# Overlapping the tail of both attention output projections with the start of the feed-forward product

A Trainium2 kernel in Tile, reviewed for correctness before it was run.

## The reference

~~~python
import jax, jax.numpy as jnp
from jax import lax
import numpy as np
D_MODEL = 1024
BATCH = 1
SEQ = 512
DEPTH = 2
GRID_W = 64
HEAD_DIM = 64
Q_BLOCK = 128
ROPE_THETA = 10000.0
EPS = 1e-6
A_HEADS = 8
A_KV_HEADS = 2
B_HEADS = 8
B_Q_RANK = 384
B_KV_RANK = 256
B_NOPE = 64
B_ROPE = 32
B_V = 64
C_HEADS = 16
C_WIN_ROWS = 8
C_WIN_COLS = 16
D_FF = 4 * D_MODEL
A_Q = A_HEADS * HEAD_DIM
A_KV = A_KV_HEADS * HEAD_DIM
EVEN_SPLITS = (A_Q, A_Q + A_KV, A_Q + 2 * A_KV, A_Q + 2 * A_KV + B_Q_RANK,
               A_Q + 2 * A_KV + B_Q_RANK + B_KV_RANK)
EVEN_IN = A_Q + 2 * A_KV + B_Q_RANK + B_KV_RANK + B_ROPE
MIX_WIDTH = A_HEADS * HEAD_DIM + B_HEADS * B_V
C_WIDTH = C_HEADS * HEAD_DIM
N_EVEN = (DEPTH + 1) // 2
N_ODD = DEPTH // 2
kernel_name = "hybrid_gqa_mla_natten_encoder"
def rmsnorm(x, g):
    xf = x.astype(jnp.float32)
    y = xf * lax.rsqrt(jnp.mean(xf * xf, axis=-1, keepdims=True) + EPS)
    return (y * g.astype(jnp.float32)).astype(x.dtype)
def rope_1d(x, pos):
    d = x.shape[-1]
    inv = ROPE_THETA ** (-jnp.arange(0, d, 2, dtype=jnp.float32) / d)
    ang = pos[:, None] * inv[None, :]
    cos = jnp.cos(ang)[:, None, :].astype(x.dtype)
    sin = jnp.sin(ang)[:, None, :].astype(x.dtype)
    x1, x2 = jnp.split(x, 2, axis=-1)
    return jnp.concatenate([x1 * cos - x2 * sin, x2 * cos + x1 * sin], axis=-1)
def axial_rope(x, row, col):
    xr, xc = jnp.split(x, 2, axis=-1)
    return jnp.concatenate([rope_1d(xr, row), rope_1d(xc, col)], axis=-1)
def block_attention(q, k, v, scale):
    b, s, hq, d = q.shape
    hkv = k.shape[2]
    g = hq // hkv
    nblk = s // Q_BLOCK
    qb = q.reshape(b, nblk, Q_BLOCK, hkv, g, d).transpose(1, 0, 3, 4, 2, 5)
    kt = k.transpose(0, 2, 1, 3)
    vt = v.transpose(0, 2, 1, 3)
    def one(qblk):
        sc = jnp.einsum('bkgqd,bksd->bkgqs', qblk, kt).astype(jnp.float32) * scale
        p = jax.nn.softmax(sc, axis=-1).astype(vt.dtype)
        return jnp.einsum('bkgqs,bksd->bkgqd', p, vt)
    o = lax.map(one, qb)
    return o.transpose(1, 0, 4, 2, 3, 5).reshape(b, s, hq, -1)
def hybrid_attention(h, w_in, a_q_norm, a_k_norm, b_q_norm, b_w_uq, b_kv_norm, b_w_ukv,
                     w_out, row, col):
    b, s, _ = h.shape
    z = h @ w_in
    qa, ka, va, cq, ckv, kr = jnp.split(z, EVEN_SPLITS, axis=-1)
    qa = axial_rope(rmsnorm(qa.reshape(b, s, A_HEADS, HEAD_DIM), a_q_norm), row, col)
    ka = axial_rope(rmsnorm(ka.reshape(b, s, A_KV_HEADS, HEAD_DIM), a_k_norm), row, col)
    va = va.reshape(b, s, A_KV_HEADS, HEAD_DIM)
    oa = block_attention(qa, ka, va, HEAD_DIM ** -0.5)
    qb = (rmsnorm(cq, b_q_norm) @ b_w_uq).reshape(b, s, B_HEADS, B_NOPE + B_ROPE)
    q_nope, q_rope = jnp.split(qb, (B_NOPE,), axis=-1)
    q_rope = axial_rope(q_rope, row, col)
    kvb = (rmsnorm(ckv, b_kv_norm) @ b_w_ukv).reshape(b, s, B_HEADS, B_NOPE + B_V)
    k_nope, vb = jnp.split(kvb, (B_NOPE,), axis=-1)
    k_rope = axial_rope(kr[:, :, None, :], row, col)
    q_full = jnp.concatenate([q_nope, q_rope], axis=-1)
    k_full = jnp.concatenate([k_nope, jnp.broadcast_to(k_rope, (b, s, B_HEADS, B_ROPE))], axis=-1)
    ob = block_attention(q_full, k_full, vb, (B_NOPE + B_ROPE) ** -0.5)
    mixed = jnp.concatenate([oa.reshape(b, s, -1), ob.reshape(b, s, -1)], axis=-1)
    return mixed @ w_out
def neighbourhood_attention(h, w_qkv, rpb, w_out):
    b, s, _ = h.shape
    rows = s // GRID_W
    wr = min(C_WIN_ROWS, rows)
    wc = C_WIN_COLS
    nblk = s // Q_BLOCK
    q, k, v = jnp.split(h @ w_qkv, 3, axis=-1)
    q = q.reshape(b, s, C_HEADS, HEAD_DIM).transpose(0, 2, 1, 3)
    k = k.reshape(b, s, C_HEADS, HEAD_DIM).transpose(0, 2, 1, 3)
    v = v.reshape(b, s, C_HEADS, HEAD_DIM).transpose(0, 2, 1, 3)
    t = jnp.arange(s, dtype=jnp.int32)
    qr, qc = t // GRID_W, t % GRID_W
    rs = jnp.clip(qr - wr // 2, 0, rows - wr)
    cs = jnp.clip(qc - wc // 2, 0, GRID_W - wc)
    kr = rs[:, None, None] + jnp.arange(wr, dtype=jnp.int32)[None, :, None]
    kc = cs[:, None, None] + jnp.arange(wc, dtype=jnp.int32)[None, None, :]
    idx = (kr * GRID_W + kc).reshape(s, wr * wc)
    ridx = jnp.broadcast_to(kr - qr[:, None, None] + (C_WIN_ROWS - 1), (s, wr, wc)).reshape(s, -1)
    cidx = jnp.broadcast_to(kc - qc[:, None, None] + (C_WIN_COLS - 1), (s, wr, wc)).reshape(s, -1)
    qbk = q.reshape(b, C_HEADS, nblk, Q_BLOCK, HEAD_DIM).transpose(2, 0, 1, 3, 4)
    blk = lambda a: a.reshape(nblk, Q_BLOCK, -1)
    scale = HEAD_DIM ** -0.5
    def one(args):
        qblk, iblk, rblk, cblk = args
        kg = jnp.take(k, iblk, axis=2)
        vg = jnp.take(v, iblk, axis=2)
        bias = rpb[:, rblk, cblk].astype(jnp.float32)
        sc = jnp.einsum('bhqd,bhqkd->bhqk', qblk, kg).astype(jnp.float32) * scale + bias[None]
        p = jax.nn.softmax(sc, axis=-1).astype(vg.dtype)
        return jnp.einsum('bhqk,bhqkd->bhqd', p, vg)
    o = lax.map(one, (qbk, blk(idx), blk(ridx), blk(cidx)))
    o = o.transpose(1, 0, 3, 2, 4).reshape(b, s, C_WIDTH)
    return o @ w_out
def sq_relu_mlp(h, w_up, w_down):
    u = jax.nn.relu(h @ w_up)
    return (u * u) @ w_down
def setup_inputs(seed: int = 0) -> dict:
    key = jax.random.key(seed)
    ks = jax.random.split(key, 20)
    def w(k, shape, fan_in):
        return jax.random.normal(k, shape, jnp.float32) * (fan_in ** -0.5)
    def gain(k, shape):
        return 1.0 + 0.05 * jax.random.normal(k, shape, jnp.float32)
    return {
        "x": jax.random.normal(ks[0], (BATCH, SEQ, D_MODEL), jnp.float32),
        "norm_mix": gain(ks[1], (DEPTH, D_MODEL)),
        "ev_w_in": w(ks[2], (N_EVEN, D_MODEL, EVEN_IN), D_MODEL),
        "ev_a_q_norm": gain(ks[3], (N_EVEN, HEAD_DIM)),
        "ev_a_k_norm": gain(ks[4], (N_EVEN, HEAD_DIM)),
        "ev_b_q_norm": gain(ks[5], (N_EVEN, B_Q_RANK)),
        "ev_b_w_uq": w(ks[6], (N_EVEN, B_Q_RANK, B_HEADS * (B_NOPE + B_ROPE)), B_Q_RANK),
        "ev_b_kv_norm": gain(ks[7], (N_EVEN, B_KV_RANK)),
        "ev_b_w_ukv": w(ks[8], (N_EVEN, B_KV_RANK, B_HEADS * (B_NOPE + B_V)), B_KV_RANK),
        "ev_w_out": w(ks[9], (N_EVEN, MIX_WIDTH, D_MODEL), MIX_WIDTH),
        "od_w_qkv": w(ks[10], (N_ODD, D_MODEL, 3 * C_WIDTH), D_MODEL),
        "od_rpb": 0.1 * jax.random.normal(ks[11], (N_ODD, C_HEADS, 2 * C_WIN_ROWS - 1, 2 * C_WIN_COLS - 1), jnp.float32),
        "od_w_out": w(ks[12], (N_ODD, C_WIDTH, D_MODEL), C_WIDTH),
        "norm_ffn": gain(ks[13], (DEPTH, D_MODEL)),
        "ffn_w_up": w(ks[14], (DEPTH, D_MODEL, D_FF), D_MODEL),
        "ffn_w_down": w(ks[15], (DEPTH, D_FF, D_MODEL), D_FF),
        "final_norm": gain(ks[16], (D_MODEL,)),
    }
def reference(x, norm_mix, ev_w_in, ev_a_q_norm, ev_a_k_norm, ev_b_q_norm, ev_b_w_uq,
              ev_b_kv_norm, ev_b_w_ukv, ev_w_out, od_w_qkv, od_rpb, od_w_out,
              norm_ffn, ffn_w_up, ffn_w_down, final_norm):
    s = x.shape[1]
    t = jnp.arange(s, dtype=jnp.int32)
    row = (t // GRID_W).astype(jnp.float32)
    col = (t % GRID_W).astype(jnp.float32)
    h = x
    for layer in range(DEPTH):
        i = layer // 2
        hn = rmsnorm(h, norm_mix[layer])
        if layer % 2 == 0:
            h = h + hybrid_attention(hn, ev_w_in[i], ev_a_q_norm[i], ev_a_k_norm[i],
                                     ev_b_q_norm[i], ev_b_w_uq[i], ev_b_kv_norm[i],
                                     ev_b_w_ukv[i], ev_w_out[i], row, col)
        else:
            h = h + neighbourhood_attention(hn, od_w_qkv[i], od_rpb[i], od_w_out[i])
        h = h + sq_relu_mlp(rmsnorm(h, norm_ffn[layer]), ffn_w_up[layer], ffn_w_down[layer])
    return rmsnorm(h, final_norm)
_drawn_inputs = setup_inputs
def setup_inputs(seed=0):
    import zlib
    import numpy as np
    out = dict(_drawn_inputs(seed))
    spreads = {}
    factors = {'norm_mix': 3.628,
     'ev_a_q_norm': 8.0,
     'ev_a_k_norm': 8.0,
     'ev_b_q_norm': 8.0,
     'ev_b_kv_norm': 8.0,
     'od_rpb': 7.032}
    for name, (base, spread) in spreads.items():
        noise = np.random.default_rng([zlib.crc32(name.encode()), seed]).standard_normal(out[name].shape)
        drawn = base * np.exp(spread * noise) if base else spread * noise
        out[name] = __import__('jax').numpy.asarray(drawn.astype(out[name].dtype))
    for name, factor in factors.items():
        out[name] = (out[name] * factor).astype(out[name].dtype)
    return out
~~~

## The kernel before

This version passed the check below.

Parts that the change does not touch are left out, as marked.

~~~python
import math
from contextlib import ExitStack
import concourse.bass as bass
import concourse.tile as tile
from concourse import mybir
from concourse._compat import with_exitstack
F32 = mybir.dt.float32
F32R = mybir.dt.float32r
I32 = mybir.dt.int32
AF = mybir.ActivationFunctionType
ALU = mybir.AluOpType
AX = mybir.AxisListType
PSUM = bass.MemoryType.PSUM
S = 512
D = 1024
P = 128
KD = D // P
FF = 4 * D
EPS = 1e-6
NEG = -1e30
NSLOT = 32
ROWS = 8
COLS = 64
C_ID, C_I1, C_I2, C_ROPE = 0, 128, 178, 182
N_CST = C_ROPE + 4 * S
# ... lines 26 to 28 left out
def encoder_kernel(ctx: ExitStack, tc: tile.TileContext, ins, out, dbg=None):
    nc = tc.nc
    PE, ACT, DVE, POOL, SP = nc.tensor, nc.scalar, nc.vector, nc.gpsimd, nc.sync
    big = ctx.enter_context(tc.tile_pool(name="big", bufs=1))
    wp = ctx.enter_context(tc.tile_pool(name="wp", bufs=3))
    scp = ctx.enter_context(tc.tile_pool(name="scp", bufs=6))
    pp = ctx.enter_context(tc.tile_pool(name="pp", bufs=5))
    tp = ctx.enter_context(tc.tile_pool(name="tp", bufs=6))
    ps = ctx.enter_context(tc.tile_pool(name="ps", bufs=1, space=PSUM))
    dr = ctx.enter_context(tc.tile_pool(name="dr", bufs=1, space=bass.MemoryType.DRAM))
# ... lines 39 to 49 left out
    class Slot:
        def __init__(self, dt=F32R):
            self.i = take()[0]
            self.t = big.tile([P, 1024], dt, tag=f"a{self.i}", name=nm("a"))
# ... lines 54 to 57 left out
    def bank(tag, bufs):
        return ps.tile([P, 512], F32, tag=tag, bufs=bufs, name=nm(tag))
    def mmb():
        return bank("mm", 3)
    def sbk():
        return bank("s", 2)
    def stb():
        return bank("t", 2)
    def ob():
        return bank("o", 1)
    def scratch(dt=F32):
        return scp.tile([P, 512], dt, tag="sc", name=nm("sc"))
    def tiny(n, dt=F32):
        return tp.tile([P, n], dt, tag=f"ti{n}", name=nm("ti"))
# ... lines 72 to 80 left out
    def spare_p(dt):
        return pp.tile([P, 512], dt, tag="p", name=nm("p"))
    def spare_b(dt):
        return scp.tile([P, 2, 256], dt, tag="bias", bufs=2, name=nm("bias")).rearrange("p a b -> p (a b)")
    def keep(shape, dt, name):
        return big.tile(shape, dt, tag=name, name=name)
# ... lines 87 to 122 left out
    def gmix(l, k):
        return gT[:, 8 * l + k : 8 * l + k + 1]
    def gffn(l, k):
        return gT[:, 16 + 8 * l + k : 17 + 8 * l + k]
    def gfin(k):
# ... lines 128 to 150 left out
    def chunk(parts, nk, ncol, heads=None, eng=None, first=False):
        raw = wp.tile([P, 1024], F32, tag="raw", bufs=4, name=nm("raw"))
# ... lines 153 to 161 left out
        hi = wp.tile([P, 1024], F32R, tag="whi", name=nm("whi"))
        lo_ = wp.tile([P, 1024], F32R, tag="wlo", bufs=4, name=nm("wlo"))
# ... lines 164 to 188 left out
    def summed_chunk(parts, nk, ncol, heads=None, eng=None):
        raw = wp.tile([P, 1024], F32, tag="raw", bufs=4, name=nm("raw"))
# ... lines 191 to 199 left out
        lo_ = wp.tile([P, 1024], F32R, tag="wlo", bufs=4, name=nm("wlo"))
# ... lines 201 to 204 left out
        hi = wp.tile([P, 1024], F32R, tag="whi", name=nm("whi"))
# ... lines 206 to 210 left out
    AHEAD, SUM, LOAD = 2, 3, 5
# ... lines 212 to 266 left out
    SEVEN = [(0, 0), (2, 2), (4, 5), (3, 3), (5, 4), (6, 1), (1, 6)]
    DST = [(0, 0), (1, 1), (1, 0), (2, 1), (2, 0), (3, 1), (3, 0)]
    reserve = [3]
    def seven_chunk(w, k0, c0, eng=None):
        slot = Slot(F32) if len(free) > reserve[0] else None
        raw = slot.t if slot else wp.tile([P, 1024], F32, tag="raw", bufs=4, name=nm("raw"))
# ... lines 273 to 281 left out
        hi = wp.tile([P, 1024], F32R, tag="whi", name=nm("whi"))
        lo = wp.tile([P, 1024], F32R, tag="wlo", bufs=4, name=nm("wlo"))
# ... lines 284 to 288 left out
    class Seven:
# ... lines 290 to 295 left out
        def at(self, kp, b):
            q = self.number(kp, b)
            return self.slots[q // 2].t.rearrange("p (q z n) -> p q z n", q=2, z=2)[:, q % 2]
        def sums(self, kp, raw, eng=POOL, held=lambda z: z):
            t = scratch() if eng is DVE else Slot(F32)
            self.raw[kp] = raw, t
# ... lines 302 to 377 left out
        def plan(self, w, c0, pairs=None):
            return [plan(w, pairs[kp] if pairs else 2 * kp, c0, DVE if pairs and c0 and kp in (2, 5) else None,
                         make=seven_chunk)
                    for kp in range(self.np)]
        def run(self, ids, evac):
            bk = group(4)
            for kp in range(self.np):
                yield from self.part(ids, kp, bk)
            self.join(bk, evac)
        def part(self, ids, kp, bk, order=range(7)):
            hi, lo = weights(ids[kp])
            for n in order:
# ... lines 390 to 396 left out
                yield 0.355
        def join(self, bk, evac):
            half = lambda b, z: b[:, 256 * z : 256 * z + 256]
            w_ = Slot(F32)
# ... lines 401 to 409 left out
    flip = [0]
    def group(n):
        flip[0] ^= 1
        if flip[0]:
            return [sbk(), stb(), stb(), ob()][:n]
        return [mmb(), mmb(), mmb(), sbk()][:n]
    MM3 = 0.69
    def product(w, k0, xk, cols, evac, banks=None, kstep=2, stride=None, eng=None, order=None, nk=None, make=None):
        nk = nk or len(xk)
        runs = []
# ... lines 420 to 453 left out
        return run()
    def product8(w, first, U, evac, eng=None):
        nk = len(U)
        ids = [plan([(0, D, rows(w, k, 1))], 1, D, None, eng, make=chunk if n < 2 else summed_chunk)
# ... lines 458 to 487 left out
    def three(n):
        return [mmb() for _ in range(n)]
    def tiles(c0, n):
        return [(c0 + o, min(P, n - o)) for o in range(0, n, P)]
    def dense(w, xk, col0, ncols, evac, k0=0):
        for _ in product(w, k0, xk, tiles(col0, ncols), evac):
            pass
# ... lines 495 to 515 left out
    def mm3(o, wh, wl, xh, xl, first, last):
        PE.matmul(o, wh, xh, start=first, stop=False)
        PE.matmul(o, wh, xl, start=False, stop=False)
        PE.matmul(o, wl, xh, start=False, stop=last)
    def split_g(src, g, dst):
        ACT.activation(dst[:, 0, :], src, AF.Copy, scale=g)
        soon(lambda: DVE.scalar_tensor_tensor(dst[:, 1, :], src, g, f32(dst[:, 0, :]), op0=ALU.mult,
                                              op1=ALU.subtract))
    def sumsq_acc(k, acc, eng=None):
        sq = acc if k == 0 else scratch()
        ACT.activation(sq, hT[:, k, :], AF.Square)
        if k:
            (eng or POOL).tensor_tensor(acc, acc, sq, op=ALU.add)
    def compact_r(acc, b=None):
        b = b or stb()
        for i in range(4):
# ... lines 532 to 538 left out
    X = [Slot() for _ in range(KD)]
    acc = pp.tile([P, S], F32, tag="p", name=nm("acc"))
# ... lines 541 to 567 left out
    XP = [s_.pair() for s_ in X]
# ... lines 569 to 600 left out
    QA = []
# ... lines 602 to 617 left out
    QS = [Slot(F32) for _ in range(2)]
# ... lines 619 to 661 left out
    KA = [Slot() for _ in range(2)]
    VA = Slot()
# ... lines 664 to 730 left out
    W = {}
# ... lines 732 to 813 left out
    QKV = [dict(Q=[], K=[], V=[]) for _ in range(2)]
    def projB(g, last):
        Q, K, V = (QKV[g][z] for z in "QKV")
# ... lines 817 to 819 left out
        def q_part():
            CQ = [s_.pair() for s_ in cqS]
            banks = three(3)
            for m in (2, 0, 1):
# ... lines 824 to 833 left out
                else:
# ... lines 835 to 837 left out
                    SP.dma_start(f32(qb[0:64, :, :]), f32(qa[64:128, :, :]))
                    for e, q in enumerate((qa, qb)):
                        j = 2 * m + e
                        SP.dma_start(f32(q[64:96, :, :]), f32(stg.pair()[32 * j : 32 * j + 32, :, :]))
# ... lines 842 to 845 left out
        def k_part():
            CK = [s_.pair() for s_ in ckS]
# ... lines 848 to 865 left out
        def v_part():
            CK = [s_.pair() for s_ in ckS]
            sB = hold["sB"]
            hi, lo = weights(iv)
            for ip in range(2):
                b = mmb()
                V.append(Slot())
                v = V[ip].t.rearrange("p (i h e) -> p i h e", i=2, h=4)
                for ii in range(2):
                    i = 2 * ip + ii
                    ts = slice(i * P, (i + 1) * P)
                    o = b[:, 256 * ii : 256 * ii + 256]
                    for k in range(2):
                        wh, wl = hi[:, k, 256:512], lo[:, k, 256:512]
                        PE.matmul(o, CK[k][:, 0, ts], wh, start=k == 0 and ii == 0, stop=False, skip_group_check=True)
                        PE.matmul(o, CK[k][:, 0, ts], wl, start=False, stop=False, skip_group_check=True)
                        PE.matmul(o, CK[k][:, 1, ts], wh, start=False, stop=k == 1, skip_group_check=True)
                    yield 0.71
                for ii in range(2):
                    i = 2 * ip + ii
                    src = b[:, 256 * ii : 256 * ii + 256].rearrange("p (h e) -> p h e", h=4)
                    ACT.activation(v[:, ii, :, 0:64], src, AF.Copy, scale=sB[:, i, 1:2])
                    DVE.scalar_tensor_tensor(v[:, ii, :, 64:128], src, sB[:, i, 1:2], f32(v[:, ii, :, 0:64]),
                                             op0=ALU.mult, op1=ALU.subtract)
            if last:
                for s_ in ckS:
                    s_.free()
        fill.add(f"q{g}", q_part())
        fill.add(f"k{g}", k_part())
        fill.add(f"v{g}", v_part())
    w_out = ins["ev_w_out"][0]
    def out_proj(w, k0, ok, cols, name):
        def ev(j, b):
            m = cols[j]
            DVE.tensor_tensor(hT[:, m, :], hT[:, m, :], b, op=ALU.add)
        gen = product(w, k0, ok, [(P * m, P) for m in cols], ev, three if name else None)
        if name:
            return name, gen
        for _ in gen:
            pass
    O = []
    folded = [0]
    def fold(o, e):
        at = folded[0] // 2 % 8
        folded[0] += 1
        kp = at // 2 - 2
        if at == 4 and e == 0:
            hold["o7"] = Seven(4)
        if e == 0 and at < 4:
            hold["pair"] = scratch()
        elif e == 0:
            if at % 2 == 0:
                hold["raw", kp] = Slot(F32), scratch()
            hold["pair"] = hold["raw", kp][0].t[:, S * (at % 2) : S * (at % 2) + S]
        a, c, pair = 64 * e, scratch(), hold["pair"]
        ACT.activation(c[0:64, :], o[64:128, :], AF.Copy)
        def add():
            DVE.tensor_tensor(pair[a : a + 64, :], o[0:64, :], c[0:64, :], op=ALU.add)
            if e and at < 4:
                O.append(Slot())
                soon_a(lambda o=O[-1]: split(pair, o.pair()))
            elif e:
                hold["o7"].tile(kp, at % 2, *hold["raw", kp])
        soon(add)
    def out_seven(w):
        two = [(2 * c, 2 * c + 1) for c in range(2)]
        ids = {}
        for ms in two:
            for kp in range(2):
                for m in ms:
                    ids[m, kp] = plan(w, 4 + 2 * kp, 256 * m, make=seven_chunk)
        def run():
            x7 = hold["o7"]
            for ms in two:
                bk = {m: group(4) for m in ms}
                for kp in range(2):
                    for m in ms:
                        for _ in x7.part([ids[m, z] for z in range(2)], kp, bk[m], (0, 3, 1, 5, 4, 2, 6) if kp else range(7)):
                            yield 0.355
                        if kp:
                            def evac(w_):
                                h2 = hT[:, 2 * m : 2 * m + 2, :]
                                DVE.tensor_tensor(h2, h2, w_.t.rearrange("p (z n) -> p z n", z=2), op=ALU.add)
                            x7.join(bk[m], evac)
            x7.free()
        return run()
    def fixed_order():
        return tc.manual_schedule(engines={mybir.EngineType.PE, mybir.EngineType.Activation, mybir.EngineType.DVE,
                                           mybir.EngineType.Pool})
    def attend(heads, step):
        late_t, late_v = [], []
        def transpose(h, i, p):
            if i % 2 == 0:
                h["pt"] = Slot(), Slot()
            h3, l3 = (s_.t.rearrange("p (k q) -> p k q", k=4)[:, :, (i % 2) * P : (i % 2 + 1) * P] for s_ in h["pt"])
            tb = stb()
            for k in range(4):
                PE.transpose(tb[:, k * P : (k + 1) * P], p[:, k * P : (k + 1) * P], ident)
            t3 = tb.rearrange("p (k q) -> p k q", k=4)
            ACT.activation(h3, t3, AF.Copy)
            DVE.tensor_tensor(l3, t3, f32(h3), op=ALU.subtract)
            if i % 2:
                late_v.append((h, i // 2, h["pt"]))
        def values(h, half, pt):
            if half == 0:
                h["o"] = ob()
            o = h["o"]
            for k in range(4):
                for n, m in enumerate(pt):
                    PE.matmul(o[:, 256 * half : 256 * half + 256], h["vlhs"](k), m.t[:, 256 * k : 256 * k + 256],
                              start=k == 0 and n == 0, stop=k == 3 and n == 1, skip_group_check=True)
            for s_ in pt:
                s_.free()
# ... lines 979 to 981 left out
        def scores(h, i):
            s = sbk()
            pl = h["passes"](i)
            for n, (lh, rh) in enumerate(pl):
                PE.matmul(s, lh, rh, start=n == 0, stop=n == len(pl) - 1)
            h["done"](i)
            t = tiny(4)
            p = pp.tile([P, 512], F32, tag="p", name=nm("p"))
# ... lines 990 to 995 left out
        for h in heads:
            for i in range(4):
                ripe = list(late_v)
                p = scores(h, i)
                if len(late_t) == 3:
                    transpose(*late_t.pop(0))
                late_t.append((h, i, p))
                if ripe:
                    values(*late_v.pop(0))
                step(h, i)
        for x in late_t:
            transpose(*x)
            while late_v:
                values(*late_v.pop(0))
            fill.run(1.5)
    def heads_A():
        for h in range(8):
            t, e, kv = h // 2, h % 2, h // 4
            if e == 0 and t < 3:
                rope_q(t + 1)
            q, k = QA[t].pair(), KA[kv].pair()
            def done(i, t=t, e=e):
                if e == 1 and t < 3 and i == 0:
                    sum_q(t + 1)
                if i == 3 and e:
                    QA[t].free()
                    if t % 2:
# ... lines 1023 to 1026 left out
    def heads_B(g):
        fill.until(f"v{g}")
        Q, K, V = (QKV[g][z] for z in "QKV")
# ... lines 1030 to 1047 left out
    def all_heads():
        yield from heads_A()
        projB(1, True)
        yield from heads_B(0)
        yield from heads_B(1)
    count = [0]
    def step(h, i):
        n = count[0]
        count[0] += 1
        if n == 0:
            hold["stq"] = stb()
# ... lines 1059 to 1066 left out
        if n == 35:
# ... lines 1068 to 1071 left out
            fill.add(*out_proj(w_out, 0, ok, [6, 7], "out"))
            hold["out7"] = out_seven(w_out)
        fill.run(1.5)
    others = product(w_in, 0, XP, tiles(128, 384), lambda j, b: ev_q(j + 1, b), lambda n: [sbk(), sbk(), ob()])
    first_z = product(w_in, 0, XP, tiles(768, 384), ev_cq, three)
    fill.add("z", first_z)
    fill.add("z", product(w_in, 0, XP, tiles(1152, 256), ev_ckv, three, eng=POOL))
    fill.add("z", rotary_key())
    fill.add("z", latents())
    projB(0, False)
    def opening():
        for k in range(6):
# ... lines 1084 to 1091 left out
            else:
# ... lines 1093 to 1095 left out
                use_w(k, 2)
            if k + 4 < KD:
                load_w(k + 4)
            if k + 3 < KD:
                split_w(k + 3)
            if k == 3:
# ... lines 1102 to 1116 left out
        ACT.activation(kg, banks[0], AF.Copy, scale=gT[:, 46:47])
        DVE.tensor_copy(r0, compact_r(acc, sbk()))
        DVE.tensor_tensor(r0sq, r0, r0, op=ALU.mult)
        last_rows(2)
# ... lines 1121 to 1124 left out
        q0 = first_q()
        next(q0)
        va = ev_va(banks[1])
        for n, _ in enumerate(others):
            if n == 0:
                next(va)
                DVE.stream_shuffle(sh, kg, sw16)
                DVE.tensor_tensor(kg, kg, cosA, op=ALU.mult)
# ... lines 1133 to 1138 left out
                stat(hold["sq0"], 1, 2, ind1(0)[:, 0:4], st, 4)
            elif n == 5:
                rs = scales(st, 4, "rsA", 0, 2)
                ka = keys(krot, rs[:, :, 2:4])
                next(ka)
            elif n == 7:
                next(va)
            elif n == 13:
                next(ka)
                next(q0)
                next(ka)
            elif n == 14:
                next(va)
                next(q0)
        for _ in range(3):
            next(first_z)
    with fixed_order():
        opening()
    for s_ in xq:
        s_.free()
    gs.free()
    attend(all_heads(), step)
    fill.until("out")
    flip[0] = 1
    for _ in hold["out7"]:
        pass
    for s_ in O:
        s_.free()
    O.clear()
    SIZES = (6, 8, 16, 2), (6, 8, 14, 4)
    def first_product(l):
        w = ins["ffn_w_up"][l]
        X = [Slot() for _ in range(KD)]
        acc = pp.tile([P, S], F32, tag="p", name=nm("acc"))
        for k in range(KD):
            split_g(hT[:, k, :], gffn(l, k), X[k].pair())
            sumsq_acc(k, acc, DVE if l or k > 4 else POOL)
        xp = [s_.pair() for s_ in X]
        U, R = [], []
        rb = keep([P, S], F32, "rb")
        state = dict(c=SIZES[l][0], ids=None, plain=False, split=iter(()), late=iter(()))
        x7 = Seven(KD)
        def ev(j, b):
            U.append(Slot())
            t = scratch()
            DVE.scalar_tensor_tensor(t, b, 0.0, rb, op0=ALU.max, op1=ALU.mult)
            uu = scratch()
            ACT.activation(uu, t, AF.Square)
            split(uu, U[-1].pair())
        def norm():
            r = compact_r(acc)
            yield
            bk = stb()
            bcast_cols(lambda i: r[:, i : i + 1].to_broadcast([P, P]), P, bk)
            ACT.activation(rb, bk, AF.Copy)
            yield
        def x_sums(kp):
            raw = Slot(F32)
            for z in range(2):
                k = 2 * kp + z
                DVE.scalar_tensor_tensor(raw.t[:, S * z : S * z + S], hT[:, k, :], gffn(l, k), rb, op0=ALU.mult,
                                         op1=ALU.mult)
            for _ in x7.sums(kp, raw):
                pass
        held = tc.keep_in_program_order
        def finish(w_, to):
            held(ACT.activation(w_.t, w_.t, AF.Relu))
            held(ACT.activation(w_.t, w_.t, AF.Square))
            yield
            if to:
                for z, u in enumerate(to):
                    src, d = w_.t[:, S * z : S * z + S], u.pair()
                    held(ACT.activation(d[:, 0, :], src, AF.Copy))
                    held(DVE.tensor_tensor(d[:, 1, :], src, f32(d[:, 0, :]), op=ALU.subtract))
                    if z == 0:
                        yield
                w_.free()
            yield
        def raw_evac(w_):
            R.append(w_)
            state["late"] = finish(w_, None)
            return True
        def pair_evac(w_):
            to = []
            for _ in range(2):
                left = state["n"] - len(U)
                to.append(Slot() if left > 3 or not state["halves"] else Halves(spare_p if left < 3 else spare_b))
                U.append(to[-1])
            state["late"] = finish(w_, to)
            return True
        def plain():
            four = product(w, 0, xp, tiles(0, 512), ev, lambda n: [mmb(), mmb(), mmb(), sbk()])
            two = product(w, 0, xp, tiles(512, 256), ev, lambda n: [sbk(), ob()], kstep=4)
            factor = norm()
            for n, _ in enumerate(four):
                for _ in range(((14, 18), (14, 18))[l].count(n)):
                    next(factor)
                if n == 20:
                    x_sums(0)
                    x_sums(1)
            for n, _ in enumerate(two):
                if n == 4:
                    x_sums(2)
                if n == 6:
                    x_sums(3)
            flip[0] = 1
            for s_ in X:
                s_.free()
            state["plain"] = True
        def later(c, n):
            for _ in state["split"] if (c, n) in ((0, 10), (0, 18), (1, 4)) else ():
                pass
            if (c, n) in ((0, 2), (0, 10), (0, 18), (1, 4)):
                state["split"] = x7.split({(0, 2): 0, (0, 10): 1, (0, 18): 2, (1, 4): 3}[c, n], tc.keep_in_program_order)
            next(state["split"], None)
        def ahead():
            state["ids"] = x7.plan(w, P * state["c"])
        def stage(n, raw=0, more=0):
            at = [], []
            if not state["plain"]:
                plain()
                at[0].extend(range(0, n, 2))
# ... lines 1261 to 1263 left out
            kinds += [1] * (nr + nu - len(kinds)) + [1] * (more // 2)
            for i, kind in enumerate(kinds):
                ids = state["ids"]
                if i < nu + nr:
                    at[kind].append(state["c"])
                state["c"] += 2
                if i < len(kinds) - 1:
                    ahead()
                for u, _ in enumerate(x7.run(ids, (pair_evac, raw_evac)[kind])):
                    if u in (14, 21, 24):
                        next(state["late"], None)
            if state["c"] == 32:
                x7.free()
            got = U[:n], R[: raw // 2], R[raw // 2 :], at, state["late"]
            U.clear()
# ... lines 1279 to 1281 left out
    bx = dr.tile([2, P, 16, 256], F32, name="bx")
    def bias_rows():
        R, F = Slot(F32), Slot(F32)
# ... lines 1285 to 1298 left out
        for c in range(16):
            SP.dma_start(bxv[0, c], Fi[:, (15 - c) * 8 : (15 - c) * 8 + 256])
            yield
            at, step = (0, 128 + (7 - c) * 8) if c < 8 else (128 + (23 - c) * 8, 248 - (23 - c) * 8)
            two = Fe[:, at : at + 2 * step].rearrange("p (z n) -> p z n", z=2)[:, :, 0:128]
            SP.dma_start(bxv[1, c].rearrange("q (z n) -> q z n", z=2), two)
            yield
        hold["tables"] = F
        yield
    def convert(u7, R):
        held = tc.keep_in_program_order
        for kp, raw in enumerate(R):
            yield from u7.sums(kp, raw, DVE, held)
            yield
            yield from u7.split(kp, held)
    def mlp(l, last=None, then=lambda: None):
# ... lines 1315 to 1318 left out
        def plain_last(k0, V):
            left = list(V)
            gens4.extend(product(w, k0, up4, tiles(512 * c, 512), lambda j, b, c=c: ev(4 * c + j, b), nk=2 * len(V))
                         for c in range(2))
            def beside(m, i):
                if m == 2 and i % 8 == 4 and left:
                    w_ = left.pop(0)
                    for z in range(2):
                        U4.append(Slot())
                        up4.append(U4[-1].pair())
                        split(w_.t[:, S * z : S * z + S], up4[-1])
                    w_.free()
            return beside
        U4 = []
        def ev(m, b):
            return DVE.tensor_tensor(hT[:, m, :], hT[:, m, :], b, op=ALU.add)
        U, _, _, (at_u, _), _ = stage(SIZES[l][0])
        up = [s_.pair() for s_ in U]
        gens = [product(w, at_u, up, tiles(512 * c, 512), lambda j, b, c=c: ev(4 * c + j, b)) for c in range(2)]
        ahead()
        for c, gen in enumerate(gens):
            for i, _ in enumerate(gen):
                later(c, i)
# ... lines 1342 to 1368 left out
        for m in range(4):
            if m == 1 and not last:
                hold["tables"].free()
            def evac(w_):
                h2 = hT[:, 2 * m : 2 * m + 2, :]
                DVE.tensor_tensor(h2, h2, w_.t.rearrange("p (z n) -> p z n", z=2), op=ALU.add)
# ... lines 1375 to 1382 left out
    XP = []
# ... lines 1384 to 1395 left out
    PC = [{} for _ in range(8)]
    def projC(t):
        def ev(j, b):
            d = PC[t]
            n_ = scratch()
# ... lines 1401 to 1457 left out
    VC = {}
# ... lines 1459 to 1494 left out
    X = [Slot() for _ in range(KD)]
    acc = pp.tile([P, S], F32, tag="p", name=nm("acc"))
# ... lines 1497 to 1499 left out
    def attend_C(step):
        late = [None]
        def unit(h, u, s, first):
# ... lines 1503 to 1510 left out
            for n in range(2):
                PE.matmul(s, lh, rh[n], start=first and n == 0, stop=n == 1, skip_group_check=True)
        def norm(p, tt):
            DVE.reciprocal(tt[:, 2:3], tt[:, 1:2])
            POOL.tensor_scalar(p, p, tt[:, 2:3], 1.0, op0=ALU.mult, op1=ALU.mult)
        def scores(h, us):
            sb = sbk()
            pt = pp.tile([P, 512], F32, tag="p", name=nm("p"))
            got = []
            for n, u in enumerate(us):
                unit(h, u, sb[:, 256 * n : 256 * n + 256], n == 0)
            for n, u in enumerate(us):
                tt = tiny(4)
                h[u] = pt[:, 256 * n : 256 * n + 256]
# ... lines 1525 to 1542 left out
        def finish(h):
            d, e = h["d"], h["e"]
            vv = [s_.t.rearrange("p (i h e) -> p i h e", i=2, h=4) for s_ in VC[h["n"] // 4]]
            o = ob()
            first = True
            for kt, lo, n, q0 in [(1, 640, 256, 64), (0, 448, 192, 0), (2, 0, 256, 192), (3, 256, 192, 320)]:
                for z, m in enumerate(h["pt"]):
                    PE.matmul(o[:, q0 : q0 + n], vv[kt // 2][:, kt % 2, h["n"] % 4, :], m.t[:, lo : lo + n],
                              start=first, stop=kt == 3 and z == 1, skip_group_check=True)
                    first = False
            for s_ in h["pt"]:
# ... lines 1554 to 1570 left out
        for n in range(16):
# ... lines 1572 to 1577 left out
            h["bias"] = scp.tile([P, 2, 256], F32, tag="bias", bufs=2, name=nm("bias"))
            SP.dma_start(h["bias"], bx[:, :, n].rearrange("t q k -> q t k"))
            w = scores(h, (3, 0))
            if prev:
                prev["pt"] = Slot(), Slot()
                turn(prev, *T1, w)
            else:
                weigh(w)
            rest(w, RATE_C - 0.15, ripe)
            w = scores(h, (1, 2))
            h["d"]["K"][e].free()
            if e:
                h["d"]["Q"].free()
            if prev:
                turn(prev, *T2, w)
            else:
                weigh(w)
            rest(w, RATE_C + 0.15, None)
            prev, ripe = h, prev
        prev["pt"] = Slot(), Slot()
        turn(prev, *T1, [])
        finish(ripe)
        turn(prev, *T2, [])
        catch_up()
        fill.until("out")
        finish(prev)
        finish_off()
    first, second = opening_C
    root = rows_r1()
    for n in range(23):
        next(first)
        if n == 2:
            for k in range(KD):
                sumsq_acc(k, acc, DVE)
    for _ in range(4):
        next(second)
    next(root)
    for _ in first:
        pass
    for n, _ in enumerate(second):
        if n == 2:
            next(root)
    for t in range(1, 8):
        fill.add(f"c{t}", projC(t))
        if t in (2, 4, 6):
            fill.add(f"c{t}", valuesC(t // 2, lambda: [mmb(), mmb()]))
    w_out1 = ins["od_w_out"][0]
    okC = [None] * 4
    rest = [out_proj(w_out1, 0, okC, cols, "out") for cols in ([0, 1, 2], [3, 4, 5], [6, 7])]
    out7 = out_seven(w_out1)
    LEAD, RATE_C = 11.0, 1.27
    def step(n):
        if n == 14:
            for s_ in X:
                s_.free()
        if n == 12:
            finish_off()
            assert len(O) == 4
            okC[:] = [s_.pair() for s_ in O]
            for x in rest:
                fill.add(*x)
    fill.run(LEAD)
    with fixed_order():
        fixed[0] = 1
        attend_C(step)
        give_low(len(ready))
        fixed[0] = 0
    flip[0] = 1
    for _ in out7:
        pass
    for s_ in O:
        s_.free()
    O.clear()
    def last_mlp():
        H = []
        G = []
        ss = keep([P, 9], F32, "ss")
        ov = out.rearrange("b (r c) d -> (b c) r d", r=ROWS)
        def half(j, c):
            return H[j].t[c] if isinstance(H[j], Halves) else H[j].t[:, S * c : S * c + S]
        def weigh(j, c, b, o=0, n=S):
            return DVE.tensor_tensor(half(j, c)[:, o : o + n], b[:, o : o + n], G[0].t[:, S * c + o : S * c + o + n], op=ALU.mult)
        def squares(j, c, b, o=0, n=S):
            sq = scratch()
            i = 4 * c + j + (o > 0)
            return ACT.activation(sq[:, 0:n], b[:, o : o + n], AF.Square, accum_out=ss[:, i : i + 1])
        def first_half(j, b):
            squares(j, 0, b)
            weigh(j, 0, b)
            DVE.tensor_scalar(ss[:, j : j + 1], ss[:, j : j + 1], 0.25 / D, 0.25 * EPS, op0=ALU.mult, op1=ALU.add)
        held = tc.keep_in_program_order
        def root(j):
            last = ss[:, 8:9] if j == 3 else ss[:, 4 + j : 5 + j]
            t = tiny(1)
            held(ACT.activation(t, last, AF.Sqrt, bias=ss[:, j : j + 1], scale=0.25 / D))
            return t, last
        def scale(j, t, last):
# ... lines 1675 to 1679 left out
            return rf
        def store(j, rf, a, b, act=False, eng=None):
            m = (b - 1) // S
            x = H[j].t[:, a:b] if not isinstance(H[j], Halves) else half(j, m)[:, a - S * m : b - S * m]
            if act:
                held(ACT.activation(x, x, AF.Copy, scale=rf))
            else:
                held(DVE.tensor_scalar(x, x, rf, None, op0=ALU.mult))
            (eng or SP).dma_start(ov[16 * j : 16 * j + 16][:, :, a:b], x)
        def second_halves(use, banks):
            def ready(j, b, o=0, n=S):
                held(squares(j, 1, b, o, n))
                held(weigh(j, 1, b, o, n))
            for j in range(2):
                use(j)
                ready(j, banks[j])
                rf = scale(j, *root(j))
                store(j, rf, 0, S, True)
                store(j, rf, S, D)
            use(2)
            ready(2, banks[2])
            r2 = root(2)
            use(3, 0, 256)
            held(squares(3, 1, banks[3], 0, 256))
            rf = scale(2, *r2)
            store(2, rf, 0, 256, True)
            store(2, rf, S, D)
            held(weigh(3, 1, banks[3], 0, 256))
            held(DVE.tensor_scalar(ss[:, 3:4], ss[:, 7:8], 0.25 / D, ss[:, 3:4], op0=ALU.mult, op1=ALU.add))
            use(3, 256, 256)
            ready(3, banks[4], 256, 256)
            r3 = root(3)
            store(2, rf, 256, S, True)
            rf = scale(3, *r3)
            store(3, rf, 0, 256, True, POOL)
            store(3, rf, 256, D)
        def seed(b, j, c, o=0, n=S):
            for q in range(o // P, (o + n) // P):
                PE.matmul(b[:, q * P : (q + 1) * P], hT[:, 4 * c + q, j * P : (j + 1) * P], ident, is_transpose=True,
                          start=q == o // P, stop=False, skip_group_check=True)
        def down(k0, nk, c, up, tail):
            ids = [plan([(0, S, rows(ins["ffn_w_down"][1], k0 + k, 2)[:, :, S * c : S * c + S])], 2, S)
                   for k in range(0, nk, 2)]
            def run():
                banks = group(4)
                if c:
                    banks.append(ob())
                def use(k, j, o=0, n=S):
                    wh, wl = (x[:, k % 2, o : o + n] for x in weights(ids[k // 2]))
                    uh, ul = (up[k][:, z, j * P : (j + 1) * P] for z in range(2))
                    b = (banks[j] if o == 0 else banks[4])[:, o : o + n]
                    if k == 0:
                        seed(banks[j] if o == 0 else banks[4], j, c, o, n)
                    PE.matmul(b, uh, wh, start=False, stop=False, skip_group_check=True)
                    PE.matmul(b, uh, wl, start=False, stop=False, skip_group_check=True)
                    PE.matmul(b, ul, wh, start=False, stop=k == nk - 1, skip_group_check=True)
                for k in range(nk - tail):
                    for j in range(4 - c):
                        use(k, j)
                if c:
                    second_halves(lambda j, o=0, n=S: [use(k, j, o, n) for k in range(nk - tail if j < 3 else 0, nk)],
                                  banks)
                    return
                for j in range(4):
                    for k in range(nk - tail, nk):
                        use(k, j)
                    first_half(j, banks[j])
                ACT.activation(tiny(1), ss[:, 3:4], AF.Sqrt)
# ... lines 1748 to 1796 left out
_INS = ["x", "norm_mix", "ev_w_in", "ev_a_q_norm", "ev_a_k_norm", "ev_b_q_norm", "ev_b_w_uq", "ev_b_kv_norm",
        "ev_b_w_ukv", "ev_w_out", "od_w_qkv", "od_rpb", "od_w_out", "norm_ffn", "ffn_w_up", "ffn_w_down",
        "final_norm"]
def kernel(**inputs):
# ... lines 1801 to 1805 left out
    for name in _INS + ["cst"]:
        a = np.ascontiguousarray(inputs[name] if name != "cst" else constants())
        arrays[f"in_{name}_dram"] = a
        aps[name] = nc.dram_tensor(f"in_{name}_dram", a.shape, mybir.dt.from_np(a.dtype), kind="ExternalInput").ap()
    out = nc.dram_tensor("out_0_dram", (1, S, D), F32, kind="ExternalOutput").ap()
# ... lines 1811 to 1815 left out
~~~

## The change

The seven-product half of each attention output projection no longer runs to its end before the feed-forward block begins. A first part runs directly after the attention (14 steps in layer 0, 7 steps in layer 1 ahead of the last head's values). The remainder runs inside `plain()` in a fixed engine order. There the residual adds, the splitting of the normalised tokens and the sums of squares are placed between its matmuls and the first matmuls of the up-projection, so that the tensor engine does not wait for them.

~~~diff
--- before.py
+++ after.py
@@ -892,8 +892,9 @@
                     s_.free()
         fill.add(f"q{g}", q_part())
         fill.add(f"k{g}", k_part())
         fill.add(f"v{g}", v_part())
+    HEAD_A, HEAD_C, NORM1, NORM2 = 14, 7, 12, 16
     w_out = ins["ev_w_out"][0]
     def out_proj(w, k0, ok, cols, name):
         def ev(j, b):
             m = cols[j]
@@ -935,21 +936,26 @@
                 for m in ms:
                     ids[m, kp] = plan(w, 4 + 2 * kp, 256 * m, make=seven_chunk)
         def run():
             x7 = hold["o7"]
-            for ms in two:
-                bk = {m: group(4) for m in ms}
-                for kp in range(2):
-                    for m in ms:
-                        for _ in x7.part([ids[m, z] for z in range(2)], kp, bk[m], (0, 3, 1, 5, 4, 2, 6) if kp else range(7)):
-                            yield 0.355
-                        if kp:
-                            def evac(w_):
-                                h2 = hT[:, 2 * m : 2 * m + 2, :]
-                                DVE.tensor_tensor(h2, h2, w_.t.rearrange("p (z n) -> p z n", z=2), op=ALU.add)
-                            x7.join(bk[m], evac)
+            use = [(m, kp) for ms in two for kp in range(2) for m in ms]
+            bk = {}
+            for c, (m, kp) in enumerate(use):
+                if kp == 0:
+                    bk[m] = group(4)
+                mine = [ids[m, z] for z in range(2)]
+                for n, _ in enumerate(x7.part(mine, kp, bk[m], (0, 3, 1, 5, 4, 2, 6) if kp else range(7))):
+                    if n == 6 and kp:
+                        x7.join(bk[m], lambda w_: hold["joined"].append((m, w_)) or True)
+                    yield c, n
             x7.free()
+        hold["joined"] = []
         return run()
+    def add_joined(eng=None):
+        m, w_ = hold["joined"].pop(0)
+        h2 = hT[:, 2 * m : 2 * m + 2, :]
+        (eng or DVE).tensor_tensor(h2, h2, w_.t.rearrange("p (z n) -> p z n", z=2), op=ALU.add)
+        w_.free()
     def fixed_order():
         return tc.manual_schedule(engines={mybir.EngineType.PE, mybir.EngineType.Activation, mybir.EngineType.DVE,
                                            mybir.EngineType.Pool})
     def attend(heads, step):
@@ -1159,22 +1165,24 @@
     gs.free()
     attend(all_heads(), step)
     fill.until("out")
     flip[0] = 1
-    for _ in hold["out7"]:
-        pass
+    for _ in range(HEAD_A):
+        next(hold["out7"])
     for s_ in O:
         s_.free()
     O.clear()
     SIZES = (6, 8, 16, 2), (6, 8, 14, 4)
     def first_product(l):
         w = ins["ffn_w_up"][l]
-        X = [Slot() for _ in range(KD)]
+        X, xp = [], []
         acc = pp.tile([P, S], F32, tag="p", name=nm("acc"))
-        for k in range(KD):
-            split_g(hT[:, k, :], gffn(l, k), X[k].pair())
-            sumsq_acc(k, acc, DVE if l or k > 4 else POOL)
-        xp = [s_.pair() for s_ in X]
+        def token(k):
+            X.append(Slot())
+            xp.append(X[-1].pair())
+            split_g(hT[:, k, :], gffn(l, k), xp[-1])
+        def square(k):
+            sumsq_acc(k, acc, DVE if k > 3 else POOL)
         U, R = [], []
         rb = keep([P, S], F32, "rb")
         state = dict(c=SIZES[l][0], ids=None, plain=False, split=iter(()), late=iter(()))
         x7 = Seven(KD)
@@ -1226,15 +1234,30 @@
                 U.append(to[-1])
             state["late"] = finish(w_, to)
             return True
         def plain():
-            four = product(w, 0, xp, tiles(0, 512), ev, lambda n: [mmb(), mmb(), mmb(), sbk()])
-            two = product(w, 0, xp, tiles(512, 256), ev, lambda n: [sbk(), ob()], kstep=4)
+            four = product(w, 0, xp, tiles(0, 512), ev, lambda n: [mmb(), mmb(), mmb(), sbk()], nk=KD)
+            two = product(w, 0, xp, tiles(512, 256), ev, lambda n: [sbk(), ob()], kstep=4, nk=KD)
             factor = norm()
+            with fixed_order():
+                for c, n in hold["out7"]:
+                    if (c, n) in ((4, 3), (5, 3)):
+                        add_joined()
+                    if (c, n) in ((5, 5), (6, 1), (6, 3), (6, 5)):
+                        token(len(X))
+                        square(len(X) - 1)
+                for n in range(NORM2 + 1):
+                    next(four)
+                    if n in (0, 2):
+                        add_joined()
+                    if n in (1, 3):
+                        for _ in range(2):
+                            token(len(X))
+                            square(len(X) - 1)
+                    if n in (NORM1, NORM2):
+                        next(factor)
             for n, _ in enumerate(four):
-                for _ in range(((14, 18), (14, 18))[l].count(n)):
-                    next(factor)
-                if n == 20:
+                if n == 2:
                     x_sums(0)
                     x_sums(1)
             for n, _ in enumerate(two):
                 if n == 4:
@@ -1599,8 +1622,11 @@
         finish(ripe)
         turn(prev, *T2, [])
         catch_up()
         fill.until("out")
+        flip[0] = 1
+        for _ in range(HEAD_C):
+            next(hold["out7"])
         finish(prev)
         finish_off()
     first, second = opening_C
     root = rows_r1()
@@ -1623,10 +1649,10 @@
             fill.add(f"c{t}", valuesC(t // 2, lambda: [mmb(), mmb()]))
     w_out1 = ins["od_w_out"][0]
     okC = [None] * 4
     rest = [out_proj(w_out1, 0, okC, cols, "out") for cols in ([0, 1, 2], [3, 4, 5], [6, 7])]
-    out7 = out_seven(w_out1)
-    LEAD, RATE_C = 11.0, 1.27
+    hold["out7"] = out_seven(w_out1)
+    LEAD, RATE_C = 11.0, 1.30
     def step(n):
         if n == 14:
             for s_ in X:
                 s_.free()
@@ -1641,11 +1667,8 @@
         fixed[0] = 1
         attend_C(step)
         give_low(len(ready))
         fixed[0] = 0
-    flip[0] = 1
-    for _ in out7:
-        pass
     for s_ in O:
         s_.free()
     O.clear()
     def last_mlp():
~~~

## The check

The check is the build for the chip, then a run in the instruction-level simulator with its race detector on. The run must end, and the outputs must be finite and agree with the reference within bounds. The ways it can end:

A. it passes
B. a data race: two accesses to the same memory (SBUF, PSUM or DRAM) that nothing orders, a PSUM bank conflict among them
C. a semaphore race: a wait that different increments can meet, or an increment or clear that is not ordered with a wait and can change what the wait sees
D. deadlock or hang: instructions wait on each other for ever, whether the build finds the cycle, the simulator stops, or the run times out
E. NaN or inf turns up in an output or on the way
F. wrong values: finite, but they differ from the reference by more than the check allows
G. a read of memory that was never written or still holds another tile's data, or an access out of bounds
H. the build refuses the kernel: no space, an operand or instruction that the hardware rules do not allow, or a check of the builder such as low-precision accumulation
I. the chip stops the program with an error

## The review, before the run

**Step counts.** `use` is (0,0),(1,0),(0,1),(1,1),(2,0),(3,0),(2,1),(3,1), with seven yields each. `HEAD_A` = 14 ends exactly after c=1 and `HEAD_C` = 7 after c=0. `plain()` therefore resumes at c=2 in layer 0 and at c=1 in layer 1. Every trigger lies at c ≥ 4, so both layers reach all of them.

**Residual order.** Joins come at n=6 of c=2, 3, 6 and 7.
- `add_joined` at (4,3) and (5,3) adds m=0 and m=1, which are hT tiles 0–3. Tokens 0–3 follow at (5,5), (6,1), (6,3) and (6,5).
- m=2 is added at n=0 of `four`, with tokens 4 and 5 at n=1. m=3 is added at n=2, with tokens 6 and 7 at n=3.
- No token or square reads a tile before its last add. Four pushes meet four pops.
- The lambda reads `m` late, but `join` appears to call it at once, as the old `evac` also needed. It returns True, as `raw_evac` does, so `w_` stays held until `add_joined` frees it.

**PSUM.** There are 3 mm, 2 s, 2 t and 1 o banks.
- With `flip[0] = 1`, m=0 takes mm×3 and s, and m=1 takes s, t, t, o: all eight banks.
- m=2 takes m=0's banks at c=4, after the join at c=2. m=3 takes m=1's at c=5, after the join at c=3.
- `four` takes mm×3 and s after the join of m=2. `norm` takes t banks at n=12 and n=16, after the join of m=3. `two` takes the other s and o.
- In layer 1, one group is open while `finish(prev)` needs only o. `finish_off()` follows before c=1 asks for s, t, t, o.
- Accumulation flags are untouched and no other group shares these banks.

**Weight order.** `out_seven` plans its chunks in the order of `use`. `four` and `two` are planned later and used later. Only the look-ahead now crosses from seven-chunks to plain chunks, which fits the raw, whi and wlo rotation if the 2/3/5 distances hold for both kinds.

**Late token list.** `xp` is empty when `product(..., nk=KD)` is built. `okC` and `up4` already rely on late indexing. With eight matmul triples per pair of k tiles, n=0 needs token 0 and n=16 needs token 4. Both were emitted earlier.

**Norm.** `acc` is complete after n=3, `compact_r` comes at n=12 and `rb` at n=16. `x_sums` starts three steps into the remainder, and `ev` comes later. The move of some square sums to the Pool engine keeps them on one accumulator with tracked dependencies.

**SBUF slots.** At the tail: up to 7 for `o7`, 4–8 tokens, 2 joined tiles and a few chunk slots guarded by `reserve`. That is below 32. The old `plain` peak was higher, and `Seven(KD)` must allocate lazily for that peak to fit.

**Fixed order and deadlock.** Dependencies point backwards in program order. The instruction earliest in that order can always get its slot if emission-order liveness stays within `bufs`. Scratch use per token is one short-lived tile, and `acc` is one of five "p" tiles.

**Least trusted place.** This is the `HEAD_C` block, which runs while `fixed[0]` is still 1 and before `finish_off()` and `give_low(len(ready))`.
- If a low weight part for c=0 were still only queued, the matmul would read an unwritten tile.
- If an evacuation of the last "out" banks were queued behind `finish(prev)`, the mm banks would deadlock.
- Other products already run in this mode and reuse the same three mm banks, during `fill.until("out")` at the latest. So `weights` and the evacuation must cope.
- `o7` kp=0 comes from heads 8–11, folded well before.

`RATE_C` 1.30 shifts filling by about three units over the whole loop. This could only hurt if slots were at their limit there.

Chances: A 70, B 2, C 1, D 10, E 2, F 3, G 6, H 5, I 1.

Forecast: A

## The result

The version passed the check.

## An earlier try

An earlier version of this change deadlocked:

~~~text
DeadlockException: Deadlock detected!
Tile a_1868_10227 (needed by I-10228, InstDMACopy from kernel.py::273) is waiting for a slot of tag 'a18' of pool 'big' (bufs=1); all of that tag's slots are held by a_1615_8939.
Tile raw_1784_9830 (needed by I-9831, InstDMACopy from kernel.py::157) is waiting for a slot of tag 'raw' of pool 'wp' (bufs=4); all of that tag's slots are held by raw_1755_9678, raw_1763_9715, raw_1770_9747, raw_1774_9779.
Tile o_1741_9581 (needed by I-9582, InstMatmult from kernel.py::1573) is waiting for a slot of tag 'o' of pool 'ps' (bufs=1); all of that tag's slots are held by o_1737_9550.
Tile whi_1756_9680 (needed by I-9682, InstActivation from kernel.py::284) is waiting for a slot of tag 'whi' of pool 'wp' (bufs=3); all of that tag's slots are held by whi_1739_9556, whi_1749_9617, whi_1752_9647.
If the tiles on a line above must be live at the same time, raise bufs= for their tag or give some of them another tag.
  line 1834, in kernel: with tile.TileContext(nc) as tc:
~~~

From that version to this one:

~~~diff
--- before.py
+++ after.py
@@ -1617,18 +1617,19 @@
                 weigh(w)
             rest(w, RATE_C + 0.15, None)
             prev, ripe = h, prev
         prev["pt"] = Slot(), Slot()
         turn(prev, *T1, [])
         finish(ripe)
         turn(prev, *T2, [])
         catch_up()
         fill.until("out")
+        flip[0] = 1
         for _ in range(HEAD_C):
             next(hold["out7"])
         finish(prev)
         finish_off()
     first, second = opening_C
     root = rows_r1()
     for n in range(23):
         next(first)
         if n == 2:
@@ -1644,36 +1645,35 @@
             next(root)
     for t in range(1, 8):
         fill.add(f"c{t}", projC(t))
         if t in (2, 4, 6):
             fill.add(f"c{t}", valuesC(t // 2, lambda: [mmb(), mmb()]))
     w_out1 = ins["od_w_out"][0]
     okC = [None] * 4
     rest = [out_proj(w_out1, 0, okC, cols, "out") for cols in ([0, 1, 2], [3, 4, 5], [6, 7])]
     hold["out7"] = out_seven(w_out1)
-    LEAD, RATE_C = 11.0, 1.27
+    LEAD, RATE_C = 11.0, 1.30
     def step(n):
         if n == 14:
             for s_ in X:
                 s_.free()
         if n == 12:
             finish_off()
             assert len(O) == 4
             okC[:] = [s_.pair() for s_ in O]
             for x in rest:
                 fill.add(*x)
     fill.run(LEAD)
     with fixed_order():
         fixed[0] = 1
         attend_C(step)
         give_low(len(ready))
         fixed[0] = 0
-    flip[0] = 1
     for s_ in O:
         s_.free()
     O.clear()
     def last_mlp():
         H = []
         G = []
         ss = keep([P, 9], F32, "ss")
         ov = out.rearrange("b (r c) d -> (b c) r d", r=ROWS)
         def half(j, c):
~~~

## Why

**The layer 1 head steps decide it.** Inside `attend_C` the order is now `fill.until("out")`, `flip[0] = 1`, seven times `next(hold["out7"])`, then `finish(prev)`. Seven steps are exactly c=0, which is (m, kp) = (0, 0), and they open one group. `group` does `flip[0] ^= 1`, so a value of 1 becomes 0 and the group is `[mmb(), mmb(), mmb(), sbk()]`. `finish(prev)` asks for `ob()`, of which there is one (`return bank("o", 1)`), and the open group does not hold it.

**The earlier try shows the slip.** There `flip[0] = 1` stood after `attend_C`. The report says `o_1741_9581` (needed by a matmul at line 1573) waits for `o_1737_9550`. Counting the printed lines plus the 23 that the change adds above it, line 1573 is the `PE.matmul(o[:, q0 : q0 + n], ...` in `finish`.

In code order the head steps come first and `finish(prev)` second. The holder fits the group of m=0, taken as `[sbk(), stb(), stb(), ob()]`. Two things support that: a `whi` tile is numbered between the two `o` tiles, and the version with the flip moved (and `RATE_C` raised) passed.

That group is released only by the join at c=2, n=6, which is emitted in `plain()`, after `finish(prev)`. The finish matmul waits for a bank whose release needs the matmuls of c=2. By the counting in `fold`, c=2 reads kp=1, which belongs to heads 12–15, so those matmuls need the last head's result, which the finish matmul has yet to produce. The waits on `raw`, `whi` and `a18` read as weight preparation backed up behind the stopped tensor engine.

`HEAD_C = 14` would run all of c=1, whose group is s, t, t, o, before `finish(prev)` and should bring the same cycle back (not run). `HEAD_A = 14` opens both groups, but in layer 0 no attention head follows it.

**Banks afterwards.** m=1 takes s, t, t, o at c=1, m=2 reuses the mm set at c=4 after m=0's join at c=2, and m=3 follows at c=5 after m=1's join at c=3. `four` then takes three mm banks and one s, `norm` takes t, and `two` takes s and o.

**Residual before token.** The dependencies follow the order in which the code writes, so that order must be right. The adds of m=0 and m=1 stand at (4,3) and (5,3), and tokens 0–3 start at (5,5). m=2 is added at n=0 of `four` and its tokens come at n=1; m=3 is added at n=2 and its tokens at n=3. A token placed before its add would read the old `hT`, with no race to report (not run).

**Joins.** The appends at c=2, 3, 6 and 7 each precede their pop. `lambda w_: hold["joined"].append((m, w_)) or True` reads `m` when it is called. A call delayed past the loop step would name another pair; the pass speaks against that.

**Late lists and norm.** `nk=KD` is needed because `nk = nk or len(xk)` would see an empty `xp`. `square(7)` is written at n=3, `compact_r` at n=12 and `rb` at n=16. `x_sums(0)` comes three steps after that.

**Not settled.** The value of `flip[0]` before the earlier head steps is inferred. This version also raised `RATE_C` to 1.30; no run separates the two edits, though the named bank points to the flip. `soon` and `finish_off` are left out, and `join` and `part` are printed only in part.

## On a chip

The pass says nothing about whether the overlap saves time on a chip; nothing shown measures it. The ScalarE skill page, "ScalarE: Activation LUTs", gives `Sqrt` a loose table budget and advises measuring it, so the accuracy of the final normalisation, which uses `AF.Sqrt`, remains to be checked there.

## The review in hindsight

The forecast was right. The deciding step was the bank count: "With `flip[0] = 1`, m=0 takes mm×3 and s", joined to "one group is open while `finish(prev)` needs only o". As far as the report shows, those two sentences state the difference between the version that passed and the one that deadlocked.

There is one gap. The review found the right block, but put its distrust in low weight parts and in evacuations queued behind `finish(prev)`. The line the block depends on is `flip[0] = 1`, moved up from behind `attend_C`. The review used that line as given and did not work out the other parity, where `group` hands out `ob()` before `finish(prev)` and the build deadlocks. It also did not draw from its remark on c=1 that running c=1 before `finish(prev)` would risk the same cycle. The residual order, the four pushes against four pops and the position of `rb` were checked with correct numbers.

## What to carry to other kernels

When part of a generator moves to an earlier place in a fixed engine order, list every bank and slot it still holds when it pauses, and check that the code written before it resumes has enough banks and slots left. If a toggle chooses between bank sets, work out its value at the new place, and move the line that sets it together with the first use. In a deadlock report, count the printed line number out to its statement and start with the wait of the lowest instruction number, here I-9582; the later waits on staging buffers may only be the queue behind it.
